# A change to a kernel

A Trainium2 kernel in Tile for eight cores. Each change is traced through the code before it is run; then its result is given, and at the end why.

## The inputs

From the reference program:

~~~python
D_MODEL = 1024
BATCH = 1
SEQ = 256
DEPTH = 1
HEAD_DIM = 64
N_HEADS = D_MODEL // 128
ATTN_WIDTH = N_HEADS * HEAD_DIM
Q_BLOCK = 128
CONV_WIDTH = D_MODEL // 2
CONV_K = 31
IN_COLS = 3 * ATTN_WIDTH + N_HEADS + 2 * CONV_WIDTH + 2 * D_MODEL
N_EXPERTS = 32
TOP_K = 4
EXPERT_FF = D_MODEL
SWIGLU_LIMIT = 7.0
SWIGLU_ALPHA = 1.702
GROUP_BLOCK = 128
PLE_DIM = 256
RMS_EPS = 1e-6
LN_EPS = 1e-5
NEG_INF = -1e30
kernel_name = "gated_fox_conformer_moe_block"
_drawn_inputs = setup_float32
def setup_float32(seed: int = 0) -> dict:
    key = jax.random.key(0)
    ks = jax.random.split(key, 32)
    L, D, E, F = DEPTH, D_MODEL, N_EXPERTS, EXPERT_FF
    f32 = jnp.float32
    def nrm(k, shape, fan_in):
        return jax.random.normal(k, shape, f32) * (fan_in ** -0.5)
    def gain(k, shape):
        return 1.0 + 0.05 * jax.random.normal(k, shape, f32)
    def small(k, shape):
        return 0.02 * jax.random.normal(k, shape, f32)
    return {
        "x": jax.random.normal(ks[0], (BATCH, SEQ, D), f32),
        "p": jax.random.normal(ks[1], (DEPTH, BATCH, SEQ, PLE_DIM), f32),
        "norm_mix": gain(ks[2], (L, D)),
        "w_in": nrm(ks[3], (L, D, IN_COLS), D),
        "b_forget": jax.random.uniform(ks[4], (L, N_HEADS), f32, 1.0, 6.0),
        "w_attn_out": nrm(ks[5], (L, ATTN_WIDTH, D), ATTN_WIDTH),
        "conv_w": nrm(ks[6], (L, CONV_K, CONV_WIDTH), CONV_K),
        "conv_b": small(ks[7], (L, CONV_WIDTH)),
        "conv_ln_g": gain(ks[8], (L, CONV_WIDTH)),
        "conv_ln_b": small(ks[9], (L, CONV_WIDTH)),
        "w_conv_out": nrm(ks[10], (L, CONV_WIDTH, D), CONV_WIDTH),
        "w_o": nrm(ks[11], (L, D, D), D),
        "norm_ffn": gain(ks[12], (L, D)),
        "w_router": nrm(ks[13], (L, D, E), D),
        "b_router": 0.01 * jax.random.normal(ks[14], (L, E), f32),
        "w_gate": nrm(ks[15], (L, E, D, F), D),
        "b_gate": small(ks[16], (L, E, F)),
        "w_up": nrm(ks[17], (L, E, D, F), D),
        "b_up": small(ks[18], (L, E, F)),
        "w_down": nrm(ks[19], (L, E, F, D), F),
        "b_down": small(ks[20], (L, E, D)),
        "norm_ple": gain(ks[21], (L, D)),
        "w_ple_gate": nrm(ks[22], (L, D, D), D),
        "w_ple_proj": nrm(ks[23], (L, PLE_DIM, D), PLE_DIM),
        "norm_final": gain(ks[24], (D,)),
    }
def setup_float32(seed=0):
    import zlib
    import numpy as np
    out = dict(_drawn_inputs(seed))
    spreads = {}
    factors = {'b_gate': 7.093, 'b_up': 8.0, 'b_down': 6.724, 'norm_ple': 6.775}
    for name, (base, spread) in spreads.items():
        noise = np.random.default_rng([zlib.crc32(name.encode()), seed]).standard_normal(out[name].shape)
        drawn = base * np.exp(spread * noise) if base else spread * noise
        out[name] = __import__('jax').numpy.asarray(drawn.astype(out[name].dtype))
    for name, factor in factors.items():
        out[name] = (out[name] * factor).astype(out[name].dtype)
    return out
def setup_inputs():
    return {k: jnp.asarray(v).astype(jnp.bfloat16) for k, v in setup_float32(0).items()}
~~~

## The kernel

This version passes the check below.

~~~python
from concourse import mybir
import concourse.bass as bass
_A = ("core_a", "core_b", "hbm")
BF = mybir.dt.bfloat16
HF = mybir.dt.float16
F32 = mybir.dt.float32
I32 = mybir.dt.int32
ALU = mybir.AluOpType
ACTF = mybir.ActivationFunctionType
AX = mybir.AxisListType
OVER = 64
C = 64
def input_shard_spec():
    return {
        "p": (None, None, _A, None),
        "w_attn_out": (None, None, _A),
        "conv_w": (None, None, _A),
        "conv_b": (None, _A),
        "conv_ln_g": (None, _A),
        "conv_ln_b": (None, _A),
        "w_conv_out": (None, None, _A),
        "w_o": (None, None, _A),
        "w_router": (None, _A, None),
        "w_gate": (None, _A, None, None),
        "b_gate": (None, _A, None),
        "w_up": (None, _A, None, None),
        "b_up": (None, _A, None),
        "w_down": (None, _A, None, None),
    }
def _rsqrt(nc, pool, x, shape, name, steps=2):
    v = nc.vector
    y = pool.tile(shape, F32, name=name + "_y")
    a = pool.tile(shape, F32, name=name + "_a")
    xh = pool.tile(shape, F32, name=name + "_h")
    v.tensor_scalar(out=y[:].bitcast(I32), in0=x.bitcast(I32), scalar1=-0.5, scalar2=float(0x5F3759DF), op0=ALU.mult, op1=ALU.add)
    v.tensor_scalar(out=xh[:], in0=x, scalar1=-0.5, scalar2=None, op0=ALU.mult)
    narrow = shape[1] <= 2
    for _ in range(steps):
        if narrow:
            for c in range(shape[1]):
                s = slice(c, c + 1)
                v.scalar_tensor_tensor(out=a[:, s], in0=y[:, s], scalar=xh[:, s], in1=y[:, s], op0=ALU.mult, op1=ALU.mult)
        else:
            v.tensor_tensor(out=a[:], in0=y[:], in1=y[:], op=ALU.mult)
            v.tensor_tensor(out=a[:], in0=a[:], in1=xh[:], op=ALU.mult)
        v.scalar_tensor_tensor(out=y[:], in0=a[:], scalar=1.5, in1=y[:], op0=ALU.add, op1=ALU.mult)
    return y
def _rsqrt_act(nc, y, x, bias, scale=1.0):
    nc.scalar.activation(out=y, in_=x, func=ACTF.Ln, scale=scale, bias=bias)
    nc.scalar.activation(out=y, in_=y, func=ACTF.Exp, scale=-0.5)
def kernel(tc, ins, outs):
    nc = tc.nc
    with tc.sbuf_pool(name="sb", bufs=1) as sb, tc.psum_pool(name="ps", bufs=1) as ps:
        _body(tc, nc, ins, outs, sb, ps)
def _body(tc, nc, ins, outs, sb, ps):
    v, act, pe, gp, sp = nc.vector, nc.scalar, nc.tensor, nc.gpsimd, nc.sync
    pid_sp = sp.partition_id()
    pid_v = v.partition_id()
    def T(shape, dt, name, **kw):
        return sb.tile(shape, dt, name=name, **kw)
    def bank(name, dt=F32, tag="mx"):
        return ps.tile([128, 512 if dt == F32 else 1024], dt, name=name, tag=tag, bufs=4 if tag == "mx" else 2)
    NB = 29
    def chunk(dt, name):
        return sb.tile([128, 8, 256], dt, name=name, tag="wch", bufs=NB)
    def scr(name, n=256):
        return sb.tile([128, n], F32, name=name, tag="scr", bufs=4)
    order = tc.manual_schedule(engines={v.engine, act.engine, pe.engine, gp.engine})
    order.__enter__()
    act.preload_act_table_set("natural_log_exp_and_others")
    X = ins["x"][0]
    W = ins["w_in"][0]
    wv_ = W.rearrange("(k p) c -> p k c", p=128)
    x_sb = chunk(BF, "x_sb")[:].rearrange("p a b -> p (a b)").rearrange("p (t d) -> p t d", t=2)
    rowa = T([8, 128], BF, "rowa")
    rowb = T([64, 128], BF, "rowb")
    rowc = T([32, 128], BF, "rowc")
    v.memset(rowb[:], 0.0)
    v.memset(rowc[:], 0.0)
    win1 = chunk(BF, "win1")
    win2 = chunk(BF, "win2")
    win3 = T([128, 8, 66], BF, "win3")
    bfg_b = T([128, 1], BF, "bfg_b")
    wmx = chunk(BF, "wmx")
    wac, wo = wmx[:, :, 0:128], wmx[:, :, 128:256]
    xc = T([128, 2, 128], BF, "xc")
    xv = X.rearrange("(s t b) d -> t s b d", s=8, t=2)
    wr = T([128, 32], BF, "wr")
    brb = T([128, 32], BF, "brb")
    ball = T([128, 128], BF, "ball")
    v.memset(ball[:], 0.0)
    bdn = T([32, 1024], BF, "bdn")
    pown = T([32, 256], BF, "pown")
    def dma(out, in_):
        return sp.dma_start(out=out, in_=in_)
    def wload(w_, dst, src, n):
        dma(w_[:, :, dst:dst + n], wv_[:, :, bass.ds(pid_sp * n + src, n)])
    dma(x_sb[:, 0, :], X[0:128, :])
    dma(rowa[:], ins["norm_mix"][0].rearrange("(k p) -> k p", p=128))
    dma(x_sb[:, 1, :], X[128:256, :])
    wload(win3, 64, 1536, 1)
    dma(bfg_b[:], ins["b_forget"][0, bass.ds(pid_sp, 1)].unsqueeze(0).broadcast_to([128, 1]))
    wload(win1, 192, 2056, 64)
    wload(win1, 128, 512, 64)
    dma(rowb[32:63, 0:64], ins["conv_w"][0])
    wload(win1, 64, 1544, 64)
    dma(rowb[25:26, 64:128], ins["conv_b"][0:1, :])
    wload(win1, 0, 0, 64)
    dma(rowb[26:27, 64:128], ins["conv_ln_g"][0:1, :])
    wload(win3, 0, 1024, 64)
    dma(rowb[27:28, 64:128], ins["conv_ln_b"][0:1, :])
    wload(win2, 0, 2568, 128)
    dma(rowc[24:25, :], ins["norm_ffn"][0:1, bass.ds(pid_sp * 128, 128)])
    wload(win2, 128, 3592, 128)
    dma(wr[:], ins["w_router"][0])
    dma(wac[0:64], ins["w_attn_out"][0].rearrange("(r d) c -> d r c", d=64))
    dma(brb[:], ins["b_router"][0:1, :].broadcast_to([128, 32]))
    dma(wac[64:128], ins["w_conv_out"][0].rearrange("(r d) c -> d r c", d=64))
    for t in range(2):
        dma(xc[:, t, :], xv[t, :, :, bass.ds(pid_sp * 128, 128)])
    dma(rowc[0:8, :], ins["norm_ffn"][0].rearrange("(k p) -> k p", p=128))
    dma(rowc[8:16, :], ins["norm_ple"][0].rearrange("(k p) -> k p", p=128))
    dma(rowc[16:24, :], ins["norm_final"].rearrange("(k p) -> k p", p=128))
    dma(wo, ins["w_o"][0].rearrange("(r d) c -> d r c", d=128))
    late = [
        (ball[0:32, :], ins["b_gate"][0].rearrange("e (k f) -> (e k) f", f=128)),
        (ball[32:64, :], ins["b_up"][0].rearrange("e (k f) -> (e k) f", f=128)),
        (bdn[:], ins["b_down"][0]),
        (pown[:], ins["p"][0, 0]),
    ]
    chunks = {}
    loads = []
    depth = [4]
    def pace(i):
        d = depth[0]
        if len(loads) >= d:
            tc.add_manual_dep(i.ins, loads[-d].ins.name, mybir.DependencyInfo(mybir.DependencyClass.Sync, mybir.DependencyReason.DATA), reason="pace")
        loads.append(i)
    def load_w(key, src):
        w = chunk(BF, "wch")
        sv = src.rearrange("(k p) c -> p k c", p=128)
        for q in range(2):
            pace(dma(w[:, q * 4:q * 4 + 4], sv[:, q * 4:q * 4 + 4]))
            if late:
                dma(*late.pop(0))
        chunks[key] = w
    def load_expert(e, n, cs):
        for c in cs:
            for m in n:
                load_w((m, e, c), ins[m][0, e, :, c * 256:(c + 1) * 256])
    id32 = T([128, 128], F32, "id32")
    gp.memset(id32[:], 1.0)
    gp.affine_select(out=id32[:], in_=id32[:], compare_op=ALU.is_equal, fill=0.0, base=0, pattern=[[-1, 128]], channel_multiplier=1)
    idb = T([128, 128], BF, "idb")
    gp.tensor_copy(idb[:], id32[:])
    idh = T([128, 128], HF, "idh")
    gp.tensor_copy(idh[:], id32[:])
    triw = T([128, 256], HF, "triw")
    gp.memset(triw[:], 1.0)
    gp.affine_select(out=triw[:, 0:128], in_=triw[:, 0:128], compare_op=ALU.is_ge, fill=0.0, base=0, pattern=[[1, 128]], channel_multiplier=-1)
    maskb = T([128, 128], BF, "maskb")
    gp.memset(maskb[:], 0.0)
    gp.affine_select(out=maskb[:], in_=maskb[:], compare_op=ALU.is_ge, fill=-1e30, base=0, pattern=[[-1, 128]], channel_multiplier=1)
    onesh = T([128, 128], HF, "onesh")
    v.memset(onesh[:], 1.0)
    onesb = T([128, 128], BF, "onesb")
    v.memset(onesb[:], 1.0)
    z2 = T([128, 288], HF, "z2")
    v.memset(z2[:], 0.0)
    eps = T([128, 1], F32, "eps")
    v.memset(eps[:], 1e-6)
    iota2 = T([128, 2, C], F32, "iota2")
    gp.iota(iota2[:], pattern=[[0, 2], [1, C]], base=1, channel_multiplier=0, allow_small_or_imprecise_dtypes=True)
    tril = T([128, 128], HF, "tril")
    gp.memset(tril[:], 1.0)
    gp.affine_select(out=tril[:], in_=tril[:], compare_op=ALU.is_gt, fill=0.0, base=0, pattern=[[1, 128]], channel_multiplier=-1)
    sel = T([128, 2, 32], HF, "sel")
    own = T([128, 2, 32], HF, "own")
    gp.memset(sel[:], 0.0)
    gp.memset(own[:], 0.0)
    l_ = T([128, 2, 40], F32, "l_")
    l2 = T([128, 2, 40], F32, "l2")
    gp.memset(l_[:], -3.0e38)
    top = T([128, 2, 8], F32, "top")
    t4 = T([128, 2, 8], F32, "t4")
    gp.memset(t4[:], -3.0e38)
    zb = T([128, 512], BF, "zb")
    v.memset(zb[:], 0.0)
    def warm(n):
        wb = bank("warm", tag="m")
        for _ in range(n):
            pe.matmul(wb[:], lhsT=onesb[:], rhs=zb[:], start=True, stop=True)
    id2 = T([128, 64], HF, "id2")
    v.tensor_tensor(out=id2[:], in0=id32[:, 0:64], in1=id32[:, 64:128], op=ALU.add)
    mine0 = T([128, 4], F32, "mine0")
    ev0 = T([128, 8, 4], F32, "ev0")
    mine1 = T([128, 256], HF, "mine1")
    ev1 = T([128, 8, 256], HF, "ev1")
    mine2 = T([128, 256], HF, "mine2")
    ev2 = T([128, 8, 256], HF, "ev2")
    mine3 = T([128, 2, 128], HF, "mine3")
    ev3 = T([128, 8, 2, 128], HF, "ev3")
    mine4 = T([128, 66], F32, "mine4")
    ev4 = T([128, 8, 66], F32, "ev4")
    ysend = T([128, 2, 1024], HF, "ysend")
    parts = ((0, 512), (512, 256), (768, 256))
    yrecv = [T([128, 2, n], HF, f"yrecv{i}") for i, (_, n) in enumerate(parts)]
    fin = T([128, 256], BF, "fin")
    finr = T([128, 8, 256], BF, "finr")
    recvs = [ev0[:], ev1[:], ev2[:], ev3[:], ev4[:], *[y[:] for y in yrecv], finr[:]]
    with tc.collective(replica_groups=[list(range(8))], shared_outs=recvs, sems=len(recvs) + 1) as cc:
        nsem = [0]
        def exch(out, in_, **kw):
            s = cc.sems[nsem[0]]
            nsem[0] += 1
            inc = cc.remote_dma_broadcast_einops(out, in_, remote_sem=s, **kw)
            cc.wait_inc(s, inc, acquire=[out])
            return cc.last_trigger
        warm(11)
        xn = chunk(HF, "xn")[:].rearrange("p a b -> p (a b)").rearrange("p (t d) -> p t d", t=2)
        ssx = T([128, 2, 2], F32, "ssx")
        for t in range(2):
            act.activation(out=xn[:, t, 0:512], in_=x_sb[:, t, 0:512], func=ACTF.Square, scale=1.0 / 32, accum_out=ssx[:, t, 0:1])
            v.tensor_tensor_reduce(out=xn[:, t, 512:1024], in0=x_sb[:, t, 512:1024], in1=x_sb[:, t, 512:1024], scale=1.0 / 1024, scalar=1e-6, op0=ALU.mult, op1=ALU.add, accum_out=ssx[:, t, 1:2])
        rx = T([128, 2], F32, "rx")
        for t in range(2):
            act.activation(out=rx[:, t:t + 1], in_=ssx[:, t, 0:1], func=ACTF.Ln, bias=ssx[:, t, 1:2])
        act.activation(out=rx[:], in_=rx[:], func=ACTF.Exp, scale=-0.5)
        b_ga = bank("b_ga", BF, tag="gu")
        pe.transpose(b_ga[:, 0:8], rowa[:], idb[0:8, 0:8])
        gmix = T([128, 8], F32, "gmix")
        v.tensor_copy(gmix[:], b_ga[:, 0:8])
        for h in range(2):
            for t in range(2):
                c = slice(h * 512, h * 512 + 512)
                v.tensor_scalar(out=xn[:, t, c], in0=x_sb[:, t, c], scalar1=rx[:, t:t + 1], scalar2=None, op0=ALU.mult)
        xnT = chunk(HF, "xnT")
        for k in range(8):
            b = bank("xtp", HF, tag="gu" if k % 2 else "m")
            for t in range(2):
                pe.transpose(b[:, t * 128:(t + 1) * 128], xn[:, t, k * 128:(k + 1) * 128], idh[:])
            if k % 2:
                act.activation(out=xnT[:, k, :], in_=b[:, 0:256], func=ACTF.Copy, scale=gmix[:, k:k + 1])
            else:
                v.tensor_scalar(out=xnT[:, k, :], in0=b[:, 0:256], scalar1=gmix[:, k:k + 1], scalar2=None, op0=ALU.mult)
        b_gb = bank("b_gb", BF, tag="m")
        pe.transpose(b_gb[:, 0:64], rowb[:], idb[0:64, 0:64])
        vec = T([128, 32], F32, "vec")
        v.tensor_copy(vec[:], b_gb[:, 0:32])
        hi = slice(64, 128)
        cbias = vec[hi, 25:26]
        ch = T([128, 2], F32, "ch")
        v.tensor_scalar(out=ch[hi], in0=vec[hi, 26:28], scalar1=0.5, scalar2=None, op0=ALU.mult)
        wT2 = T([128, 16], HF, "wT2")
        for s in range(2):
            v.tensor_scalar(out=wT2[s * 64:(s + 1) * 64, :], in0=b_gb[0:64, 32:64].rearrange("p (j s) -> p s j", s=2)[:, s, :], scalar1=0.5, scalar2=None, op0=ALU.mult)
        dg = T([128, 16, 64], HF, "dg")
        gp.tensor_tensor(out=dg[:], in0=id2[:].unsqueeze(1).broadcast_to([128, 16, 64]), in1=wT2[:].unsqueeze(2).broadcast_to([128, 16, 64]), op=ALU.mult)
        b_v = bank("b_v")
        b_kg = bank("b_kg")
        b_qa = bank("b_qa")
        b_g = bank("b_g")
        for t in range(2):
            for k in range(8):
                pe.matmul(b_v[:, 128 + t:129 + t], lhsT=xnT[:, k, t * 128:(t + 1) * 128], rhs=win3[:, k, 64:65], start=k == 0, stop=k == 7)
        for k in range(8):
            pe.matmul(b_kg[:, 0:256], lhsT=win1[:, k, 128:256], rhs=xnT[:, k, :], start=k == 0, stop=k == 7)
        for k in range(8):
            pe.matmul(b_qa[:, 0:256], lhsT=win1[:, k, 0:128], rhs=xnT[:, k, :], start=k == 0, stop=k == 7)
        bfg = T([128, 1], F32, "bfg")
        v.tensor_copy(bfg[:], bfg_b[:])
        fa = T([128, 2], F32, "fa")
        act.activation(out=fa[:], in_=b_v[:, 128:130], func=ACTF.Abs, bias=bfg[:])
        act.activation(out=fa[:], in_=fa[:], func=ACTF.Exp, scale=-1.0)
        act.activation(out=fa[:], in_=fa[:], func=ACTF.Ln, bias=1.0)
        nfl = T([128, 2], F32, "nfl")
        v.tensor_scalar(out=nfl[:], in0=b_v[:, 128:130], scalar1=-1.0, scalar2=bfg[:], op0=ALU.mult, op1=ALU.subtract)
        nlf = T([128, 2], F32, "nlf")
        v.scalar_tensor_tensor(out=nlf[:], in0=nfl[:], scalar=0.0, in1=fa[:], op0=ALU.max, op1=ALU.add)
        nl = T([128, 2, 2], HF, "nl")
        v.tensor_copy(nl[:, 0, :], nlf[:])
        v.tensor_tensor(out=nl[:, 1, :], in0=nlf[:], in1=nl[:, 0, :], op=ALU.subtract)
        tg = scr("tg")
        act.activation(out=tg[hi, :], in_=b_kg[hi, 0:256], func=ACTF.Tanh, scale=0.5)
        v.scalar_tensor_tensor(out=z2[hi, 29:285], in0=tg[hi, :], scalar=1.0, in1=b_qa[hi, 0:256], op0=ALU.add, op1=ALU.mult)
        v.tensor_copy(z2[0:64, 30:286], z2[hi, 29:285])
        qT = T([64, 256], HF, "qT")
        kT = T([64, 256], HF, "kT")
        act.activation(out=qT[:], in_=b_qa[0:64, 0:256], func=ACTF.Copy, scale=0.125)
        act.activation(out=kT[:], in_=b_kg[0:64, 0:256], func=ACTF.Copy)
        b_c = bank("b_c", tag="gu")
        for j in range(16):
            pe.matmul(b_c[hi, 0:256], lhsT=dg[:, j, :], rhs=z2[:, 2 * j:2 * j + 256], start=j == 0, stop=j == 15)
        zc = scr("zc")
        zs = T([128, 2, 256], HF, "zs")
        sqc = T([128, 256], BF, "sqc")
        act.activation(out=zc[hi], in_=b_c[hi, 0:256], func=ACTF.Identity, bias=cbias)
        act.activation(out=sqc[hi], in_=b_c[hi, 0:256], func=ACTF.Square, bias=cbias)
        v.tensor_scalar(out=zs[hi, 0, :], in0=b_c[hi, 0:256], scalar1=cbias, scalar2=None, op0=ALU.add)
        b_s = bank("b_s", tag="m")
        for t in range(2):
            pe.matmul(b_s[:, t:t + 1], lhsT=zs[hi, 0, t * 128:(t + 1) * 128], rhs=onesh[hi, 0:1], start=True, stop=True)
            pe.matmul(b_s[:, 2 + t:3 + t], lhsT=sqc[hi, t * 128:(t + 1) * 128], rhs=onesb[hi, 0:1], start=True, stop=True)
        v.tensor_copy(mine0[:], b_s[:, 0:4])
        exch(ev0[:], mine0[:], repeat="R p f -> S p R f")
        for t in range(2):
            for k in range(8):
                pe.matmul(b_v[:, t * 64:t * 64 + 64], lhsT=xnT[:, k, t * 128:(t + 1) * 128], rhs=win3[:, k, 0:64], start=k == 0, stop=k == 7)
        vt = T([128, 2, 64], HF, "vt")
        pt = T([128, 3, 128], HF, "pt")
        b_pt = bank("b_pt", HF, tag="m")
        sc = {}
        for i in (1, 0):
            n = 128 * (i + 1)
            s_ = sc[i] = bank(f"b_s{i}", tag="gu")
            pe.matmul(s_[:, 0:n], lhsT=qT[:, i * 128:(i + 1) * 128], rhs=kT[:, 0:n], start=True, stop=False, skip_group_check=True)
            for q in range(2):
                pe.matmul(s_[:, 0:n], lhsT=nl[:, q, 0:1].broadcast_to([128, 128]), rhs=triw[:, 0:n], start=False, stop=False, skip_group_check=True)
            if i:
                for q in range(2):
                    pe.matmul(s_[:, 128:256], lhsT=nl[:, q, 1:2].broadcast_to([128, 128]), rhs=triw[:, 0:128], start=False, stop=False, skip_group_check=True)
            pe.matmul(s_[:, n - 128:n], lhsT=idh[:], rhs=maskb[:], start=False, stop=True, skip_group_check=True)
        nm, pr, rs, rr, ph = {}, {}, {}, {}, {}
        for i in (1, 0):
            nm[i] = T([128, 1], F32, f"nm{i}")
            pr[i] = scr(f"pr{i}")
            rs[i] = T([128, 1], F32, f"rs{i}")
            rr[i] = T([128, 1], F32, f"rr{i}")
            ph[i] = T([128, 256], HF, f"ph{i}")
        def row_max(i):
            n = 128 * (i + 1)
            v.tensor_reduce(out=nm[i][:], in_=sc[i][:, 0:n], axis=AX.X, op=ALU.max, negate=True)
            act.activation(out=pr[i][:, 0:n], in_=sc[i][:, 0:n], func=ACTF.Exp, bias=nm[i][:], accum_out=rs[i][:])
        def scale_rows(i):
            n = 128 * (i + 1)
            v.tensor_scalar(out=ph[i][:, 0:n], in0=pr[i][:, 0:n], scalar1=rr[i][:], scalar2=None, op0=ALU.mult)
            for kt in range(i + 1):
                j = i + kt
                pe.transpose(b_pt[:, j * 128:(j + 1) * 128], ph[i][:, kt * 128:(kt + 1) * 128], idh[:])
        st = T([128, 4], F32, "st")
        mu = T([128, 2], F32, "mu")
        var = T([128, 2], F32, "var")
        zc2 = scr("zc2")
        v.tensor_copy(vt[:].rearrange("p t c -> p (t c)"), b_v[:, 0:128])
        row_max(1)
        v.tensor_reduce(out=st[:], in_=ev0[:].rearrange("p r c -> p c r"), axis=AX.X, op=ALU.add)
        row_max(0)
        v.scalar_tensor_tensor(out=var[:], in0=st[:, 0:2], scalar=1.0 / (512 * 512), in1=st[:, 0:2], op0=ALU.mult, op1=ALU.mult)
        v.reciprocal(rr[1][:], rs[1][:])
        v.scalar_tensor_tensor(out=var[:], in0=st[:, 2:4], scalar=1.0 / 512, in1=var[:], op0=ALU.mult, op1=ALU.subtract)
        scale_rows(1)
        v.tensor_scalar(out=var[:], in0=var[:], scalar1=0.0, scalar2=1e-5, op0=ALU.max, op1=ALU.add)
        v.reciprocal(rr[0][:], rs[0][:])
        v.tensor_scalar(out=mu[:], in0=st[:, 0:2], scalar1=1.0 / 512, scalar2=None, op0=ALU.mult)
        scale_rows(0)
        rl = _rsqrt(nc, sb, var[:], [128, 2], "rl")
        v.tensor_copy(pt[:].rearrange("p a b -> p (a b)"), b_pt[:, 0:384])
        b_o = bank("b_o", tag="m")
        pe.matmul(b_o[0:64, 0:128], lhsT=vt[:, 0, :], rhs=pt[:, 0, :], start=True, stop=True)
        pe.matmul(b_o[0:64, 128:256], lhsT=vt[:, 0, :], rhs=pt[:, 1, :], start=True, stop=False)
        pe.matmul(b_o[0:64, 128:256], lhsT=vt[:, 1, :], rhs=pt[:, 2, :], start=False, stop=True)
        act.activation(out=mine1[0:64, :], in_=b_o[0:64, 0:256], func=ACTF.Copy)
        exch(ev1[0:64], mine1[0:64], repeat="R p f -> S p R f")
        rs4 = T([128, 2, 2], F32, "rs4")
        v.tensor_copy(rs4[:, :, 0], rl[:])
        v.scalar_tensor_tensor(out=rs4[:, :, 1], in0=mu[:], scalar=-1.0, in1=rl[:], op0=ALU.mult, op1=ALU.mult)
        rsp = T([128, 2, 4], BF, "rsp")
        v.tensor_copy(rsp[:, 0, :], rs4[:].rearrange("p t q -> p (t q)"))
        v.tensor_tensor(out=rsp[:, 1, :], in0=rs4[:].rearrange("p t q -> p (t q)"), in1=rsp[:, 0, :], op=ALU.subtract)
        v.tensor_scalar(out=zc2[hi], in0=zc[hi], scalar1=ch[hi, 0:1], scalar2=None, op0=ALU.mult)
        b_l = bank("b_l", tag="gu")
        for tq in range(4):
            for q in range(2):
                pe.matmul(b_l[:, tq * 128:(tq + 1) * 128], lhsT=rsp[:, q, tq:tq + 1].broadcast_to([128, 128]), rhs=idb[:], start=q == 0, stop=q == 1)
        blv = b_l[:].rearrange("p (t q c) -> p t q c", t=2, q=2)
        def halves(a):
            return a.rearrange("p (t c) -> p t c", t=2)
        sh2 = scr("sh2")
        act.activation(out=halves(sh2[hi]), in_=blv[hi, :, 1, :], func=ACTF.Identity, scale=ch[hi, 0:1], bias=ch[hi, 1:2])
        v.tensor_tensor(out=halves(zc2[hi]), in0=blv[hi, :, 0, :], in1=halves(zc2[hi]), op=ALU.mult)
        v.tensor_tensor(out=zc2[hi], in0=zc2[hi], in1=sh2[hi], op=ALU.add)
        act.activation(out=sh2[hi], in_=zc2[hi], func=ACTF.Tanh)
        v.scalar_tensor_tensor(out=mine1[hi], in0=sh2[hi], scalar=1.0, in1=zc2[hi], op0=ALU.add, op1=ALU.mult)
        exch(ev1[hi], mine1[hi], repeat="R p f -> S p R f")
        for j in range(2):
            for k in range(8):
                pe.matmul(b_g[:, j * 256:(j + 1) * 256], lhsT=win2[:, k, j * 128:(j + 1) * 128], rhs=xnT[:, k, :], start=k == 0, stop=k == 7)
        sg = T([128, 512], F32, "sg")
        act.activation(out=sg[:], in_=b_g[:], func=ACTF.Tanh, scale=0.5)
        b_xt = bank("b_xt", BF, tag="m")
        for t in range(2):
            pe.transpose(b_xt[:, t * 128:(t + 1) * 128], xc[:, t, :], idb[:])
        xcT = scr("xcT")
        act.activation(out=xcT[:], in_=b_xt[:, 0:256], func=ACTF.Copy)
        b_gc = bank("b_gc", BF, tag="m")
        pe.transpose(b_gc[:, 0:32], rowc[:], idb[0:32, 0:32])
        vec2 = T([128, 32], F32, "vec2")
        act.activation(out=vec2[:], in_=b_gc[:, 0:32], func=ACTF.Copy)
        gffn, gple, gfin, gown = vec2[:, 0:8], vec2[:, 8:16], vec2[:, 16:24], vec2[:, 24:25]
        wrg = T([128, 32], HF, "wrg")
        v.tensor_scalar(out=wrg[:], in0=wr[:], scalar1=gown, scalar2=None, op0=ALU.mult)
        m32 = T([128, 32], F32, "m32")
        v.tensor_reduce(out=m32[:], in_=id32[:].rearrange("p (r b) -> p b r", r=4), axis=AX.X, op=ALU.add)
        s32 = T([128, 16], F32, "s32")
        v.tensor_reduce(out=s32[:], in_=id32[:].rearrange("p (r b) -> p b r", r=8), axis=AX.X, op=ALU.add)
        for t in range(2):
            v.tensor_copy(sel[:, t, t * 16:(t + 1) * 16], s32[:])
            v.tensor_copy(own[:, t, t * 16:(t + 1) * 16], id32[:, bass.ds(pid_v * 16, 16)])
        act.preload_act_table_set("natural_log_exp_and_others")
        b_a = bank("b_a")
        b_cc = bank("b_cc")
        for r in range(8):
            pe.matmul(b_a[:, 0:256], lhsT=wac[0:64, r, :], rhs=ev1[0:64, r, :], start=r == 0, stop=r == 7)
        warm(4)
        for r in range(8):
            pe.matmul(b_cc[:, 0:256], lhsT=wac[64:128, r, :], rhs=ev1[64:128, r, :], start=r == 0, stop=r == 7)
        ma = scr("ma")
        mc = scr("mc")
        v.scalar_tensor_tensor(out=ma[:], in0=sg[:, 0:256], scalar=1.0, in1=b_a[:, 0:256], op0=ALU.add, op1=ALU.mult)
        v.scalar_tensor_tensor(out=mc[:], in0=sg[:, 256:512], scalar=1.0, in1=b_cc[:, 0:256], op0=ALU.add, op1=ALU.mult)
        v.tensor_tensor(
            out=mine2[:].rearrange("p (t s b) -> p s t b", s=8, t=2),
            in0=ma[:].rearrange("p (s t b) -> p s t b", s=8, t=2),
            in1=mc[:].rearrange("p (s t b) -> p s t b", s=8, t=2),
            op=ALU.add,
        )
        exch(ev2[:], mine2[:], repeat="R p f -> S p R f")
        warm(12)
        b_ht = bank("b_ht")
        for r in range(8):
            pe.matmul(b_ht[:, 0:256], lhsT=wo[:, r, :], rhs=ev2[:, r, :], start=r == 0, stop=r == 7)
        b_h = bank("b_h")
        for t in range(2):
            for r in range(8):
                pe.matmul(b_h[:, t * 128:(t + 1) * 128], lhsT=ev2[:, r, t * 128:(t + 1) * 128], rhs=wo[:, r, :], start=r == 0, stop=r == 7)
        hcT = T([128, 256], HF, "hcT")
        v.scalar_tensor_tensor(out=hcT[:], in0=b_ht[:, 0:256], scalar=0.5, in1=xcT[:], op0=ALU.mult, op1=ALU.add)
        sqh = T([128, 256], BF, "sqh")
        act.activation(out=sqh[:], in_=hcT[:], func=ACTF.Square)
        b_r = bank("b_r", tag="m")
        for t in range(2):
            pe.matmul(b_r[:, 2 + t * 32:34 + t * 32], lhsT=hcT[:, t * 128:(t + 1) * 128], rhs=wrg[:], start=True, stop=True)
            pe.matmul(b_r[:, t:t + 1], lhsT=sqh[:, t * 128:(t + 1) * 128], rhs=onesb[:, 0:1], start=True, stop=True)
        v.tensor_copy(mine4[:], b_r[:, 0:66])
        exch(ev4[:], mine4[:], repeat="R p f -> S p R f")
        v.scalar_tensor_tensor(out=mine3[:], in0=b_h[:, 0:256].rearrange("p (t c) -> p t c", t=2), scalar=0.5, in1=xc[:], op0=ALU.mult, op1=ALU.add)
        exch(ev3[:], mine3[:], repeat="R p t f -> S p R t f")
        lg = T([128, 66], F32, "lg")
        v.tensor_reduce(out=lg[:, 0:2], in_=ev4[:, :, 0:2].rearrange("p r c -> p c r"), axis=AX.X, op=ALU.add)
        rh = T([128, 2], F32, "rh")
        _rsqrt_act(nc, rh[:], lg[:, 0:2], eps[:], 1.0 / 1024)
        v.tensor_reduce(out=lg[:, 2:66], in_=ev4[:, :, 2:66].rearrange("p r c -> p c r"), axis=AX.X, op=ALU.add)
        hs = T([128, 8, 2, 128], HF, "hs")
        for t in range(2):
            v.scalar_tensor_tensor(out=l_[:, t, 0:32], in0=lg[:, 2 + t * 32:34 + t * 32], scalar=rh[:, t:t + 1], in1=brb[:], op0=ALU.mult, op1=ALU.add)
        for t in range(2):
            v.max(top[:, t, :], l_[:, t, 0:32])
        v.tensor_copy(t4[:, :, 0:4], top[:, :, 0:4])
        for t in range(2):
            v.match_replace(l2[:, t, :], t4[:, t, :], l_[:, t, :], -2.0e38)
        mloc = T([128, 2, 4], HF, "mloc")
        v.tensor_tensor(out=mloc[:], in0=l2[:, :, bass.ds(pid_v * 4, 4)], in1=l_[:, :, bass.ds(pid_v * 4, 4)], op=ALU.not_equal)
        warm(12)
        b_p = bank("b_p", tag="gu")
        pe.matmul(b_p[:, 0:4], lhsT=tril[:], rhs=mloc[:, 0, :], start=True, stop=True)
        pe.matmul(b_p[:, 4:8], lhsT=onesh[:], rhs=mloc[:, 0, :], start=True, stop=False)
        pe.matmul(b_p[:, 4:8], lhsT=tril[:], rhs=mloc[:, 1, :], start=False, stop=True)
        act.activation(out=hs[:, :, 0, :], in_=ev3[:, :, 0, :], func=ACTF.Copy, scale=rh[:, 0:1])
        pos = T([128, 2, 4], F32, "pos")
        v.scalar_tensor_tensor(out=pos[:].rearrange("p t e -> p (t e)"), in0=b_p[:, 0:8], scalar=1.0, in1=mloc[:].rearrange("p t e -> p (t e)"), op0=ALU.add, op1=ALU.mult)
        pg = T([128, 2, 4, C], HF, "pg")
        for t in range(2):
            v.tensor_tensor(
                out=pg[:, t], in0=iota2[:, 0, :].unsqueeze(1).broadcast_to([128, 4, C]),
                in1=pos[:, t, :].unsqueeze(2).broadcast_to([128, 4, C]), op=ALU.is_equal,
            )
        v.tensor_scalar(out=hs[:, :, 1, :], in0=ev3[:, :, 1, :], scalar1=rh[:, 1:2], scalar2=None, op0=ALU.mult)
        xg = T([128, 8, 4 * C], HF, "xg")
        for k in range(8):
            b = bank("b_xg")
            for t in range(2):
                pe.matmul(b[:, 0:256], lhsT=hs[:, k, t, :], rhs=pg[:, t].rearrange("p e c -> p (e c)"), start=t == 0, stop=t == 1)
            if k % 2:
                act.activation(out=xg[:, k, :], in_=b[:, 0:256], func=ACTF.Copy, scale=gffn[:, k:k + 1])
            else:
                v.tensor_scalar(out=xg[:, k, :], in0=b[:, 0:256], scalar1=gffn[:, k:k + 1], scalar2=None, op0=ALU.mult)
        pgT = T([128, 4, 2, 128], HF, "pgT")
        def make_pgt(e):
            b = bank("b_pgt", HF, tag="m")
            for t in range(2):
                pw = T([128, 2, C], HF, "pw", tag="pw", bufs=2)
                v.tensor_scalar(out=pw[:], in0=iota2[:], scalar1=pos[:, t, e:e + 1], scalar2=gloc[:, t, e:e + 1], op0=ALU.is_equal, op1=ALU.mult)
                pe.transpose(b[:, t * 128:(t + 1) * 128], pw[:].rearrange("p a c -> p (a c)"), idh[:])
            act.activation(out=pgT[:, e].rearrange("p t c -> p (t c)"), in_=b[:, 0:256], func=ACTF.Copy)
        def load_all(es):
            for e in es:
                if e == 2:
                    depth[0] = 6
                load_expert(e, ("w_gate", "w_up"), range(4))
                load_expert(e, ("w_down",), range(2 if e == 3 else 4))
        load_all((0, 1, 2))
        def load_ple(c):
            load_w(("ple", 0, c), ins["w_ple_gate"][0, :, c * 256:(c + 1) * 256])
        def load_rest():
            load_all((3,))
            depth[0] = 4
            wpp = chunk(BF, "wpp")[:].rearrange("p a b -> p (a b)").rearrange("p (t d) -> p t d", t=2)
            load_expert(3, ("w_down",), range(2, 4))
            pace(dma(wpp, ins["w_ple_proj"][0].rearrange("(k p) c -> p k c", p=128)))
            depth[0] = 3
            for c in range(3):
                load_ple(c)
            return wpp
        over_loads = []
        def behind(i):
            for o in over_loads:
                if o.ins.engine == i.ins.engine:
                    tc.add_manual_dep(i.ins, o.ins.name, mybir.DependencyInfo(mybir.DependencyClass.NoSync, mybir.DependencyReason.SCHED_ONLY), reason="flag first")
        def gate_up(e, hf):
            gu = ps.tile([128, 4, 2, C], F32, name="gu", tag="gu", bufs=2)
            for f in range(4):
                ft = hf * 4 + f
                cch, co = ft // 2, (ft % 2) * 128
                for q, n in enumerate(("w_gate", "w_up")):
                    r = q * 32 + e * 8 + ft
                    i = pe.matmul(gu[:, f, q, :], lhsT=ball[:], rhs=idh[:, r:r + 1].broadcast_to([128, C]), start=True, stop=False)
                    if f == q == 0:
                        behind(i)
                    for k in range(8):
                        pe.matmul(gu[:, f, q, :], lhsT=chunks[n, e, cch][:, k, co:co + 128], rhs=xg[:, k, e * C:(e + 1) * C], start=False, stop=k == 7)
            g1 = T([128, 4, C], F32, "g1", tag="g1", bufs=2)
            t1 = T([128, 4, C], F32, "t1", tag="t1", bufs=2)
            u1 = T([128, 4, C], F32, "u1", tag="u1", bufs=2)
            ht = T([128, 4, C], HF, "ht", tag="ht", bufs=4)
            fl = lambda a: a[:].rearrange("p a b -> p (a b)")
            behind(v.tensor_scalar(out=g1[:], in0=gu[:, :, 0, :], scalar1=7.0, scalar2=None, op0=ALU.min))
            behind(act.activation(out=t1[:], in_=g1[:], func=ACTF.Tanh, scale=0.851))
            v.tensor_scalar(out=u1[:], in0=gu[:, :, 1, :], scalar1=7.0, scalar2=-7.0, op0=ALU.min, op1=ALU.max)
            v.scalar_tensor_tensor(out=fl(u1), in0=fl(u1), scalar=1.0, in1=fl(g1), op0=ALU.add, op1=ALU.mult)
            v.scalar_tensor_tensor(out=fl(ht), in0=fl(t1), scalar=1.0, in1=fl(u1), op0=ALU.add, op1=ALU.mult)
            return ht
        ybk = {}
        def down(e, c, hts):
            b = bank("ye", tag="m")
            for f in range(4):
                for hf in range(2):
                    pe.matmul(b[hf * 64:(hf + 1) * 64, 0:256], lhsT=hts[hf][:, f, :], rhs=chunks["w_down", e, c][:, hf * 4 + f, :], start=f == 0, stop=f == 3)
            ye = T([128, 256], HF, "ye16", tag="ye16", bufs=3)
            act.activation(out=ye[:], in_=b[:, 0:256], func=ACTF.Copy)
            return ye
        def scatter(e, c, ye):
            for t in range(2):
                if (t, c // 2) not in ybk:
                    ybk[t, c // 2] = bank(f"y{t}{c // 2}")
                pe.matmul(ybk[t, c // 2][:, (c % 2) * 256:(c % 2 + 1) * 256], lhsT=pgT[:, e, t, :], rhs=ye[:], start=e == 0 and c % 2 == 0, stop=e == 3, skip_group_check=True)
        def overflow_pass():
            gfb = T([128, 2, 4], F32, "gfb")
            v.scalar_tensor_tensor(out=gfb[:], in0=pos[:], scalar=C + 0.5, in1=gloc[:], op0=ALU.is_gt, op1=ALU.mult)
            wbuf, xT, hT, yacc = finr, ev1, ev2, ysend
            v.memset(yacc[:], 0.0)
            b = bank("b_bT", tag="gu")
            pe.matmul(b[:, 0:64], lhsT=ball[:], rhs=idb[:, 0:64], start=True, stop=True)
            bT = T([128, 64], F32, "bT")
            v.tensor_copy(bT[:], b[:, 0:64])
            for k in range(8):
                b = bank("b_xT", HF, tag="m")
                for t in range(2):
                    pe.transpose(b[:, t * 128:(t + 1) * 128], hs[:, k, t, :], idh[:])
                v.tensor_scalar(out=xT[:, k, :], in0=b[:, 0:256], scalar1=gffn[:, k:k + 1], scalar2=None, op0=ALU.mult)
            def fetch(n, e, c):
                src = ins[n][0, bass.ds(e, 1), :, bass.ds(c * 256, 256)]
                act.dma_start(out=wbuf[:], in_=src.rearrange("o (k p) c -> p (o k) c", p=128))
            with tc.For_i(0, 4) as e:
                with tc.For_i(0, 4) as c:
                    gub = []
                    for n in ("w_gate", "w_up"):
                        fetch(n, e, c)
                        b = bank("b_gu", tag="gu")
                        for f in range(2):
                            for k in range(8):
                                pe.matmul(b[:, f * 256:(f + 1) * 256], lhsT=wbuf[:, k, f * 128:(f + 1) * 128], rhs=xT[:, k, :], start=k == 0, stop=k == 7)
                        gub.append(b)
                    for f in range(2):
                        cs = slice(f * 256, (f + 1) * 256)
                        g1 = T([128, 256], F32, "og1", tag="g1", bufs=2)
                        t1 = T([128, 256], F32, "ot1", tag="t1", bufs=2)
                        u1 = T([128, 256], F32, "ou1", tag="u1", bufs=2)
                        r = e * 8 + c * 2 + f
                        v.tensor_scalar(out=g1[:], in0=gub[0][:, cs], scalar1=bT[:, bass.ds(r, 1)], scalar2=7.0, op0=ALU.add, op1=ALU.min)
                        act.activation(out=t1[:], in_=g1[:], func=ACTF.Tanh, scale=0.851)
                        v.tensor_scalar(out=u1[:], in0=gub[1][:, cs], scalar1=bT[:, bass.ds(r + 32, 1)], scalar2=7.0, op0=ALU.add, op1=ALU.min)
                        v.tensor_scalar(out=u1[:], in0=u1[:], scalar1=-7.0, scalar2=1.0, op0=ALU.max, op1=ALU.add)
                        v.tensor_tensor(out=u1[:], in0=u1[:], in1=g1[:], op=ALU.mult)
                        v.scalar_tensor_tensor(out=hT[:, bass.ds(c * 2 + f, 1), :].rearrange("p o t -> p (o t)"), in0=t1[:], scalar=1.0, in1=u1[:], op0=ALU.add, op1=ALU.mult)
                with tc.For_i(0, 4) as c:
                    fetch("w_down", e, c)
                    for t in range(2):
                        b = bank("b_dn", tag="m")
                        for k in range(8):
                            pe.matmul(b[:, 0:256], lhsT=hT[:, k, t * 128:(t + 1) * 128], rhs=wbuf[:, k, :], start=k == 0, stop=k == 7)
                        ya = yacc[:, t, bass.ds(c * 256, 256)]
                        v.scalar_tensor_tensor(out=ya, in0=b[:, 0:256], scalar=gfb[:, t, bass.ds(e, 1)], in1=ya, op0=ALU.mult, op1=ALU.add)
            for t in range(2):
                for q in range(2):
                    pe.matmul(ybk[t, q][:], lhsT=idh[:], rhs=yacc[:, t, q * 512:(q + 1) * 512], start=False, stop=False, skip_group_check=True)
        def send(i):
            c0, n = parts[i]
            for t in range(2):
                o, src = ysend[:, t, c0:c0 + n], ybk[t, c0 // 512][:, c0 % 512:c0 % 512 + n]
                if t:
                    act.activation(out=o, in_=src, func=ACTF.Copy)
                else:
                    v.tensor_copy(o, src)
            return exch(yrecv[i][:], ysend[:, :, c0:c0 + n], rearrange="R (S b) t f -> S (R b) t f")
        def owner_terms():
            pownh = T([32, 256], HF, "pownh")
            gp.tensor_copy(pownh[:], pown[:])
            gh = T([128, 2, 32], HF, "gh")
            gp.tensor_copy(gh[:], gate[:])
            b_gt = bank("b_gt", tag="m")
            for t in range(2):
                pe.matmul(b_gt[0:32, 0:32], lhsT=gh[:, t, :], rhs=own[:, t, :], start=t == 0, stop=t == 1)
            gT = T([32, 32], HF, "gT")
            v.tensor_copy(gT[:], b_gt[0:32, 0:32])
            b_re = bank("b_re", tag="m")
            for k in range(8):
                for t in range(2):
                    pe.matmul(b_re[:, k * 32:(k + 1) * 32], lhsT=ev3[:, k, t, :], rhs=own[:, t, :], start=k == 0 and t == 0, stop=False, skip_group_check=True)
            for k in range(8):
                pe.matmul(b_re[:, k * 32:(k + 1) * 32], lhsT=bdn[:, k * 128:(k + 1) * 128], rhs=gT[:], start=False, stop=k == 7, skip_group_check=True)
            res = T([128, 256], HF, "res")
            act.activation(out=res[:], in_=b_re[:, 0:256], func=ACTF.Copy)
            b_pT = bank("b_pT", HF, tag="m")
            for k in range(2):
                pe.transpose(b_pT[:, k * 32:(k + 1) * 32], pownh[:, k * 128:(k + 1) * 128], idh[0:32, 0:32])
            pT = T([128, 2, 32], HF, "pT")
            v.tensor_copy(pT[:].rearrange("p a b -> p (a b)"), b_pT[:, 0:64])
            return res, pT
        for e in range(4):
            hts = [gate_up(e, 0)]
            if e == 0:
                nm8 = T([128, 2], F32, "nm8")
                v.tensor_scalar(out=nm8[:], in0=top[:, :, 0], scalar1=-1.0, scalar2=None, op0=ALU.mult)
                ex = T([128, 2, 32], F32, "ex")
                ex4 = T([128, 2, 4], F32, "ex4")
                den = T([128, 2], F32, "den")
                for t in range(2):
                    act.activation(out=ex4[:, t, :], in_=t4[:, t, 0:4], func=ACTF.Exp, bias=nm8[:, t:t + 1], accum_out=den[:, t:t + 1])
                    act.activation(out=ex[:, t, :], in_=l_[:, t, 0:32], func=ACTF.Exp, bias=nm8[:, t:t + 1])
                v.reciprocal(den[:], den[:])
                mask = T([128, 2, 32], F32, "mask")
                v.tensor_tensor(out=mask[:], in0=l2[:, :, 0:32], in1=l_[:, :, 0:32], op=ALU.not_equal)
                gate = T([128, 2, 32], F32, "gate")
                for t in range(2):
                    v.scalar_tensor_tensor(out=gate[:, t, :], in0=ex[:, t, :], scalar=den[:, t:t + 1], in1=mask[:, t, :], op0=ALU.mult, op1=ALU.mult)
                b_n = bank("b_n", tag="m")
                for t in range(2):
                    pe.matmul(b_n[:, 0:4], lhsT=onesh[:], rhs=mloc[:, t, :], start=t == 0, stop=t == 1)
                nmax = T([128, 1], F32, "nmax")
                v.tensor_reduce(out=nmax[:], in_=b_n[:, 0:4], axis=AX.X, op=ALU.max)
                ovf = T([128, 1], I32, "ovf")
                v.tensor_scalar(out=ovf[:], in0=nmax[:], scalar1=OVER + 0.5, scalar2=None, op0=ALU.is_gt)
                gloc = T([128, 2, 4], F32, "gloc")
                v.tensor_scalar(out=gloc[:], in0=gate[:, :, bass.ds(pid_v * 4, 4)], scalar1=0.5, scalar2=None, op0=ALU.mult)
            make_pgt(e)
            if e == 1:
                over_loads, (over,) = nc.values_load_multi_w_load_instructions(ovf[0:1, 0:1], min_val=0, max_val=1)
                tc.mark_branch_hint_location("over")
            hts.append(gate_up(e, 1))
            if e == 0:
                order.__exit__(None, None, None)
            if e < 3:
                yes = [down(e, 0, hts)]
                for c in range(4):
                    if c < 3:
                        yes.append(down(e, c + 1, hts))
                    scatter(e, c, yes[c])
            if e == 1:
                res, pT = owner_terms()
            if e == 2:
                with tc.If(over != 0, preferred_fallthrough_block=True, label="over"):
                    overflow_pass()
                wpp = load_rest()
        order = tc.manual_schedule(engines={v.engine, act.engine, pe.engine, gp.engine})
        order.__enter__()
        warm(3)
        for c in range(4):
            y = down(3, c, hts)
            warm(1)
            scatter(3, c, y)
            if c == 1:
                yT = ps.tile([128, 8, 32], F32, name="yT", tag="gu", bufs=2)
                pe.matmul(yT[:].rearrange("p k j -> p (k j)"), lhsT=idh[:], rhs=res[:], start=True, stop=False, skip_group_check=True)
            if c < 3:
                warm(1)
            if c:
                last = send(c - 1)
        act.preload_act_table_set("natural_log_exp_and_others")
        w = chunk(BF, "wch")
        chunks["ple", 0, 3] = w
        for q in range(2):
            i = dma(w[:, q * 4:q * 4 + 4], ins["w_ple_gate"][0, q * 512:q * 512 + 512, 768:1024].rearrange("(k p) c -> p k c", p=128))
            tc.add_manual_dep(i.ins, last.ins.name, mybir.DependencyInfo(mybir.DependencyClass.Sync, mybir.DependencyReason.DATA), reason="pace")
        b_pp = bank("b_pp", tag="m")
        for m in range(8):
            for k in range(2):
                pe.matmul(b_pp[:, m * 32:(m + 1) * 32], lhsT=wpp[:, k, m * 128:(m + 1) * 128], rhs=pT[:, k, :], start=k == 0, stop=k == 1)
        pp = T([128, 256], F32, "pp")
        act.activation(out=pp[:], in_=b_pp[:, 0:256], func=ACTF.Copy, scale=0.5)
        hpp = scr("hpp")
        sq = T([128, 8, 32], BF, "sq")
        hg = T([128, 8, 32], HF, "hg")
        b_ss = bank("b_ss")
        b_pg = bank("b_pg")
        def ple(m, ks):
            for k in ks:
                pe.matmul(b_pg[:, m * 32:(m + 1) * 32], lhsT=chunks["ple", 0, m // 2][:, k, (m % 2) * 128:(m % 2 + 1) * 128], rhs=hg[:, k, :], start=k == 0 and m == 0, stop=k == 7, skip_group_check=True)
        for i, (c0, n) in enumerate(parts):
            k0, k1 = c0 // 128, (c0 + n) // 128
            for k in range(k0, k1):
                for t in range(2):
                    pe.matmul(yT[:, k, :], lhsT=yrecv[i][:, t, (k - k0) * 128:(k - k0 + 1) * 128], rhs=sel[:, t, :], start=False, stop=t == 1, skip_group_check=True)
            act.activation(out=sq[:, k0:k1], in_=yT[:, k0:k1, :], func=ACTF.Square)
            v.tensor_tensor(out=hg[:, k0:k1], in0=yT[:, k0:k1, :], in1=gple[:, k0:k1].unsqueeze(2).broadcast_to([128, k1 - k0, 32]), op=ALU.mult)
            for k in range(k0, k1):
                pe.matmul(b_ss[:, 0:32], lhsT=onesb[:], rhs=sq[:, k, :], start=k == 0, stop=k == 7)
            for m in range(2):
                ple(m, range(k0, k1))
        rp = T([128, 32], F32, "rp")
        _rsqrt_act(nc, rp[:], b_ss[:, 0:32], eps[:], 1.0 / 1024)
        act.preload_act_table_set("exp_and_others")
        v.tensor_tensor(out=hpp[:], in0=yT[:].rearrange("p k j -> p (k j)"), in1=pp[:], op=ALU.add)
        ar = scr("ar")
        h3 = scr("h3")
        sq3 = T([128, 8, 32], BF, "sq3")
        hf16 = T([128, 8, 32], HF, "hf16")
        b_s3 = bank("b_s3")
        b_f = bank("b_f", HF, tag="gu")
        def piece(m0, m1, final):
            c, n = slice(m0 * 32, m1 * 32), m1 - m0
            three = lambda a: a.rearrange("p (m j) -> p m j", m=n)
            v.tensor_tensor(out=three(ar[:, c]), in0=three(b_pg[:, c]), in1=rp[:].unsqueeze(1).broadcast_to([128, n, 32]), op=ALU.mult)
            act.activation(out=ar[:, c], in_=ar[:, c], func=ACTF.Tanh, scale=0.5)
            if final:
                act.preload_act_table_set("natural_log_exp_and_others")
            v.tensor_tensor(out=h3[:, c], in0=ar[:, c], in1=pp[:, c], op=ALU.mult)
            v.tensor_tensor(out=h3[:, c], in0=h3[:, c], in1=hpp[:, c], op=ALU.add)
            if final:
                v.tensor_tensor(out=sq3[:, m0:m1], in0=three(h3[:, c]), in1=three(h3[:, c]), op=ALU.mult)
            else:
                act.activation(out=sq3[:, m0:m1], in_=three(h3[:, c]), func=ACTF.Square)
            v.tensor_tensor(out=hf16[:, m0:m1], in0=three(h3[:, c]), in1=gfin[:, m0:m1].unsqueeze(2).broadcast_to([128, n, 32]), op=ALU.mult)
        def piece_pe(m0, m1):
            for k in range(m0, m1):
                pe.matmul(b_s3[:, 0:32], lhsT=onesb[:], rhs=sq3[:, k, :], start=k == 0, stop=k == 7)
            for k in range(m0, m1):
                pe.transpose(b_f[(k // 2) * 32:(k // 2 + 1) * 32, (k % 2) * 128:(k % 2 + 1) * 128], hf16[:, k, :], idh[:])
        for m in range(2, 6):
            ple(m, range(8))
        piece(0, 6, False)
        for ks in (range(4), range(4, 8)):
            for m in range(6, 8):
                ple(m, ks)
        piece(6, 8, True)
        piece_pe(0, 6)
        piece_pe(6, 8)
        s3 = T([128, 1], F32, "s3")
        s3j = T([128, 32], F32, "s3j")
        v.tensor_tensor_reduce(out=s3j[:], in0=b_s3[:, 0:32], in1=m32[:], scale=1.0 / 1024, scalar=0.0, op0=ALU.mult, op1=ALU.add, accum_out=s3[:])
        r3 = T([128, 1], F32, "r3")
        _rsqrt_act(nc, r3[:], s3[:], eps[:])
        v.tensor_scalar(out=fin[:], in0=b_f[:, 0:256], scalar1=r3[:], scalar2=None, op0=ALU.mult)
        exch(finr[:], fin[:], repeat="R p f -> S p R f")
        order.__exit__(None, None, None)
    ov = outs[0][0].rearrange("(r j) (q c) -> q j r c", j=32, q=4)
    for q in range(4):
        (sp, act)[q % 2].dma_start(out=ov[q], in_=finr[q * 32:(q + 1) * 32])
~~~

## The check

Each version is built for the chip and then run in the instruction-level simulator with its race detector on. The run must end, and the outputs must be finite and agree with the reference within bounds. A version can fail by a data race, a semaphore race, a deadlock, NaN or inf, wrong values, a read of memory that it has not written, or a refusal by the build. The simulator fills memory that was never written with NaN and refuses most reads of bytes that still belong to an earlier tile. Tile gives a tile its slot at its first write; tiles of one tag take their slots in the order in which the code first writes them, while other ready work may be reordered; a deadlock over slots is found when the kernel is built.

## Change 1, to the kernel above

~~~diff
--- before.py
+++ after.py
@@ -82,7 +82,7 @@
     win3 = T([128, 8, 66], BF, "win3")
     bfg_b = T([128, 1], BF, "bfg_b")
     wmx = chunk(BF, "wmx")
-    wac, wo = wmx[:, :, 0:128], wmx[:, :, 128:256]
+    wac, wo = (wmx[:].rearrange("p a b -> p (a b)").rearrange("p (h j c) -> p h j c", h=2, j=8)[:, h] for h in range(2))
     xc = T([128, 2, 128], BF, "xc")
     xv = X.rearrange("(s t b) d -> t s b d", s=8, t=2)
     wr = T([128, 32], BF, "wr")
@@ -98,9 +98,11 @@
     dma(x_sb[:, 0, :], X[0:128, :])
     dma(rowa[:], ins["norm_mix"][0].rearrange("(k p) -> k p", p=128))
     dma(x_sb[:, 1, :], X[128:256, :])
+    dma(wac[0:64], ins["w_attn_out"][0].rearrange("(p j) c -> p j c", j=8))
+    dma(wac[64:128], ins["w_conv_out"][0].rearrange("(p j) c -> p j c", j=8))
     wload(win3, 64, 1536, 1)
+    wload(win1, 192, 2056, 64)
     dma(bfg_b[:], ins["b_forget"][0, bass.ds(pid_sp, 1)].unsqueeze(0).broadcast_to([128, 1]))
-    wload(win1, 192, 2056, 64)
     wload(win1, 128, 512, 64)
     dma(rowb[32:63, 0:64], ins["conv_w"][0])
     wload(win1, 64, 1544, 64)
@@ -112,17 +114,15 @@
     wload(win2, 0, 2568, 128)
     dma(rowc[24:25, :], ins["norm_ffn"][0:1, bass.ds(pid_sp * 128, 128)])
     wload(win2, 128, 3592, 128)
-    dma(wr[:], ins["w_router"][0])
-    dma(wac[0:64], ins["w_attn_out"][0].rearrange("(r d) c -> d r c", d=64))
-    dma(brb[:], ins["b_router"][0:1, :].broadcast_to([128, 32]))
-    dma(wac[64:128], ins["w_conv_out"][0].rearrange("(r d) c -> d r c", d=64))
-    for t in range(2):
-        dma(xc[:, t, :], xv[t, :, :, bass.ds(pid_sp * 128, 128)])
-    dma(rowc[0:8, :], ins["norm_ffn"][0].rearrange("(k p) -> k p", p=128))
-    dma(rowc[8:16, :], ins["norm_ple"][0].rearrange("(k p) -> k p", p=128))
-    dma(rowc[16:24, :], ins["norm_final"].rearrange("(k p) -> k p", p=128))
-    dma(wo, ins["w_o"][0].rearrange("(r d) c -> d r c", d=128))
+    dma(wo, ins["w_o"][0].rearrange("(p j) c -> p j c", j=8))
     late = [
+        (xc[:, 0, :], xv[0, :, :, bass.ds(pid_sp * 128, 128)]),
+        (xc[:, 1, :], xv[1, :, :, bass.ds(pid_sp * 128, 128)]),
+        (rowc[0:8, :], ins["norm_ffn"][0].rearrange("(k p) -> k p", p=128)),
+        (rowc[8:16, :], ins["norm_ple"][0].rearrange("(k p) -> k p", p=128)),
+        (rowc[16:24, :], ins["norm_final"].rearrange("(k p) -> k p", p=128)),
+        (wr[:], ins["w_router"][0]),
+        (brb[:], ins["b_router"][0:1, :].broadcast_to([128, 32])),
         (ball[0:32, :], ins["b_gate"][0].rearrange("e (k f) -> (e k) f", f=128)),
         (ball[32:64, :], ins["b_up"][0].rearrange("e (k f) -> (e k) f", f=128)),
         (bdn[:], ins["b_down"][0]),
@@ -147,7 +147,9 @@
     def load_expert(e, n, cs):
         for c in cs:
             for m in n:
-                load_w((m, e, c), ins[m][0, e, :, c * 256:(c + 1) * 256])
+                if (m, e, c) not in chunks:
+                    load_w((m, e, c), ins[m][0, e, :, c * 256:(c + 1) * 256])
+    load_expert(0, ("w_gate", "w_up"), range(2))
     id32 = T([128, 128], F32, "id32")
     gp.memset(id32[:], 1.0)
     gp.affine_select(out=id32[:], in_=id32[:], compare_op=ALU.is_equal, fill=0.0, base=0, pattern=[[-1, 128]], channel_multiplier=1)
@@ -360,7 +362,7 @@
         pe.matmul(b_o[0:64, 128:256], lhsT=vt[:, 0, :], rhs=pt[:, 1, :], start=True, stop=False)
         pe.matmul(b_o[0:64, 128:256], lhsT=vt[:, 1, :], rhs=pt[:, 2, :], start=False, stop=True)
         act.activation(out=mine1[0:64, :], in_=b_o[0:64, 0:256], func=ACTF.Copy)
-        exch(ev1[0:64], mine1[0:64], repeat="R p f -> S p R f")
+        exch(ev1[0:64], mine1[0:64], repeat="R (p j) f -> S (R p) j f", sizes={"j": 8})
         rs4 = T([128, 2, 2], F32, "rs4")
         v.tensor_copy(rs4[:, :, 0], rl[:])
         v.scalar_tensor_tensor(out=rs4[:, :, 1], in0=mu[:], scalar=-1.0, in1=rl[:], op0=ALU.mult, op1=ALU.mult)
@@ -381,7 +383,7 @@
         v.tensor_tensor(out=zc2[hi], in0=zc2[hi], in1=sh2[hi], op=ALU.add)
         act.activation(out=sh2[hi], in_=zc2[hi], func=ACTF.Tanh)
         v.scalar_tensor_tensor(out=mine1[hi], in0=sh2[hi], scalar=1.0, in1=zc2[hi], op0=ALU.add, op1=ALU.mult)
-        exch(ev1[hi], mine1[hi], repeat="R p f -> S p R f")
+        exch(ev1[hi], mine1[hi], repeat="R (p j) f -> S (R p) j f", sizes={"j": 8})
         for j in range(2):
             for k in range(8):
                 pe.matmul(b_g[:, j * 256:(j + 1) * 256], lhsT=win2[:, k, j * 128:(j + 1) * 128], rhs=xnT[:, k, :], start=k == 0, stop=k == 7)
@@ -424,7 +426,7 @@
             in1=mc[:].rearrange("p (s t b) -> p s t b", s=8, t=2),
             op=ALU.add,
         )
-        exch(ev2[:], mine2[:], repeat="R p f -> S p R f")
+        exch(ev2[:], mine2[:], repeat="R (p j) f -> S (R p) j f", sizes={"j": 8})
         warm(12)
         b_ht = bank("b_ht")
         for r in range(8):
~~~

### Trace

1. The hunks, in order.
 - `wac, wo` become two halves of flattened `wmx` (tag `wch`), each [128, 8, 128].
 - The `wac` loads move ahead of the `win` loads and read rows as `(p j) c -> p j c`; two small loads swap places.
 - `wo` loads as `(p j)`. The two `xc` loads, three `rowc` loads, `wr` and `brb` move into `late`, which grows from 4 to 11 entries.
 - `load_expert` skips keys already in `chunks`; expert 0 gate/up for c 0 and 1 load early.
 - Three exchanges (`ev1[0:64]`, `ev1[hi]`, `ev2`) take a new einops string and `sizes={"j": 8}`.

2. The `wmx` view. A chunk is 8*256 = 2048 elements per partition. `"p (h j c) -> p h j c", h=2, j=8` gives c = 128, and `[:, h]` for h = 0 covers elements 0..1023, h = 1 covers 1024..2047. The halves are disjoint and fill the tile. The generator yields exactly two values, so the unpacking holds. Later uses `wac[0:64, r, :]`, `wac[64:128, r, :]` and `wo[:, r, :]` give [64,128], [64,128] and [128,128] with unit step: legal for the stationary and moving operands, at the same partitions as before.

3. Do the weight rows match the exchanged rows? `w_attn_out` is sharded on its last axis, so locally it is [512, 128]. With j=8, p = 64 and `wac[P, j]` = row 8P+j. The exchange splits `mine1[0:64]` as 64 = 8*8 (p of 8, j of 8), and the sender R's row 8p+j lands at partition 8R+p, slot j.
 - R=0, p=0, j=0: feature 0; partition 0, slot 0, weight row 0.
 - R=3, p=5, j=2: local row 42, global 3*64+42 = 234; partition 29, slot 2, weight row 29*8+2 = 234.
 - R=7, p=7, j=7: global 511; partition 63, slot 7, row 511.
 In general 64R+8p+j = 8(8R+p)+j. The contraction pairs the same feature on both sides; only the summing order changes.

4. The conv half: `ev1[hi]` has partitions 64..127, sender R writes 64+8R..64+8R+7, and `wac[64:128]` holds `w_conv_out` row 8(P-64)+j. The sender's channels are 64R + local, as `conv_w` and the others are sharded on that axis. Same identity; it matches.

5. `ev2`: `mine2` has 128 rows, p = 16, so R's row 8p+j lands at partition 16R+p, slot j. `wo[P, j]` = row 8P+j. R=0: row 0 at 0. R=5, p=9, j=4: global 640+76 = 716; partition 89, slot 4, row 716. R=7, p=15, j=7: 1023 at partition 127, slot 7. Both `b_ht` (lhsT `wo[:, r, :]`) and `b_h` (lhsT `ev2[:, r, ...]`) use the same slot r on both operands. The token axis f is untouched, so `xcT` and `xc` line up as before.

6. Is every byte of `ev1` and `ev2` written? Eight senders times 8 partitions fill 64; eight times 16 fill 128; each partition gets 8 slots of 256. No sender overlaps another. Shapes: `ev1[0:64]` is [64, 8, 256], which is `(R p) j f` with R=8, p=8. It fits.

7. Can the source `(p j) f` mis-address? The Trainium skill's DMA page warns that an SBUF access pattern whose non-leading dim steps whole partitions lands in the wrong bytes. A view `p j f` of `mine1` would have j stepping one partition. However, the order p, j, f is exactly the order of the 64 plain partitions by 256, so the source can be walked with partition as its leading dim; on the destination j is a free-axis step and only `(R p)` steps partitions. Which form `remote_dma_broadcast_einops` emits is not printed, nor is its handling of `sizes`. The printed `rearrange="R (S b) t f -> S (R b) t f"` shows only that it takes groups on the partition axis. This stays a residual risk rather than a finding.

8. Semaphores. The exchanges are still ten: ev0, ev1 twice, ev2, ev4, ev3, three `yrecv`, `finr`; `sems=len(recvs) + 1` = 9+1 = 10. Each has its own index through `nsem[0]`, and the increment waited for is the one the call returns (`cc.wait_inc(s, inc, acquire=[out])`). The acquired regions are the same slices as before. PE reads of `ev1` follow both waits in program order.

9. `late` pops. The early call makes 2 c's times 2 names = 4 `load_w` calls, two halves each, so 8 pops: xc0, xc1, rowc[0:8], rowc[8:16], rowc[16:24], wr, brb, `ball[0:32]`. These are traced before `id32`, hence before the readers `b_xt`, `b_gc`, `wrg`, `l_` and `mine3`. The other three (`ball[32:64]`, `bdn`, `pown`) pop at the first three halves of `load_all`, before `gate_up` and `owner_terms` are traced. Had the early call covered fewer chunks the readers would have been traced first; eight pops cover the seven moved loads. Tile therefore sees write before read for each.

10. Memsets against the moved loads: `v.memset(rowc[:], 0.0)` and `v.memset(ball[:], 0.0)` precede them in the code, so the write-after-write edges hold. `rowc[24:25]` is still loaded in the main list. Rows 25..31 stay zero.

11. Skipped keys. `load_all((0,1,2))` for e=0 meets c=0 and 1 already in `chunks` and goes on with c=2, 3, then down. The order of `loads` is therefore unchanged, and so is pacing: `loads[-d]` with d=4 always names an earlier DMA. For e=3 the `w_down` ranges 0..1 and 2..3 are disjoint. No load is dropped.

12. Slots of `wch`, 29. First writes now run x_sb, wmx, win1, win2, four expert chunks, xn, xnT (10 tiles), then 19 more expert chunks. Index 29 (e1 down c3) is the first to need a freed slot. Even under strict rotation it waits for x_sb, 30 for wmx, 31 win1, 32 win2, 33 for the first e0 chunk: all consumed before expert 1's last down or expert 2's gate. The final tile, index 58, waits for 29. No cycle appears. xn now follows four DMA first writes, but those wait only for earlier DMAs and have free slots.

13. Could the SP queue block? The early loads wait only on DMA completions by `pace`, never on a compute result, so `xc` and `rowc` arrive without help from PE or VectorE. No cycle.

14. Reuse in `overflow_pass`: `xT, hT` = `ev1`, `ev2`, fully rewritten before being read, in shapes unchanged. Closed.

15. Weighing. Layout, counts, slots and order all agree. The riskiest new access is the `ev1`/`ev2` exchange with a split source partition axis; the `(p j) c -> p j c` weight loads carry the same permutation, which closes the values. What remains is the unseen builder's treatment of `sizes` and of that axis. The forecast is a pass.

Verdict before the run: it passes the check (chance of passing: 84 in 100).

### Result

The version passed the check.

## Why change 1 passed

A near version produced NaN or inf:

~~~text
concourse.bass_interp.WorkerFailure: Worker process crashed during simulation: 1 (exit code 1), 2 (exit code 1), 3 (exit code 1), 4 (exit code 1), 5 (exit code 1), 6 (exit code 1), 7 (exit code 1), 8 (exit code 1)
Worker 1 raised bass_rust.NonfiniteError: b_xt_491 has 32768 nan elements, 100%
(The other workers' errors are in this exception's `raised`, and on stderr.)
~~~

From that version to this one:

~~~diff
--- before.py
+++ after.py
@@ -148,5 +148,7 @@
         for c in cs:
             for m in n:
-                load_w((m, e, c), ins[m][0, e, :, c * 256:(c + 1) * 256])
+                if (m, e, c) not in chunks:
+                    load_w((m, e, c), ins[m][0, e, :, c * 256:(c + 1) * 256])
+    load_expert(0, ("w_gate", "w_up"), range(2))
     id32 = T([128, 128], F32, "id32")
     gp.memset(id32[:], 1.0)
~~~

The moved loads sit in `late` and are issued only as `load_w` runs. The easiest break was a reader traced ahead of its load. The line that holds it is `load_expert(0, ("w_gate", "w_up"), range(2))`, placed before `id32`: four `load_w` calls, two halves each, eight pops. The first seven are the moved loads, both `xc` halves first. So each of these tiles has its write ahead of `b_xt`, `b_gc`, `wrg`, `l_` and `mine3`.

The near version lacks that call. There the first pop comes in `load_all((0, 1, 2))`, which stands after `pe.transpose(b_xt[:, t * 128:(t + 1) * 128], xc[:, t, :], idb[:])`. Nothing had written `xc`, so the transposes read the simulator's NaN fill. The message fits: 128 partitions by 256 columns is 32768 elements, 100%. It names `b_xt`, not `xc`; `xc` is the source, since the only other operand, `idb`, is written earlier and already used.

Two rules decide it: Tile takes a dependency from the order in which accesses are traced, which the two runs agree with, and the check states that unwritten memory is NaN. The guard `not in chunks` keeps `load_all` from loading the four chunks twice.

On a chip. No chip run of this version is shown, and a pass in the simulator leaves that open.

The trace in hindsight. Step 9 decided it, by counting eight pops ahead of the readers. Step 13 is false: "never on a compute result" and "without help from PE or VectorE". The popped `rowc` loads follow `v.memset(rowc[:], 0.0)`, and the eighth pop, `ball[0:32]`, follows `v.memset(ball[:], 0.0)`, the edges step 10 itself names. Both memsets wait for nothing on SP, so no cycle arises. Step 9's "the readers would have been traced first" is too wide: three chunks give six pops and leave only `brb` late among the seven moved loads (not run). The other counts hold: ten exchanges, ten semaphores, `wch` index 58. Step 7 rested on the unprinted einops code; the pass settles that doubt for the simulator.

To carry over. When loads move into a list drained as a side effect of other calls, count the pops made before each reader is traced, and check that the call doing the draining stands above that reader.
